# A change to a kernel

A Trainium2 kernel in raw Bass. Each change is traced through the code before it is run; then its result is given, and at the end why.

## The inputs

From the reference program:

~~~python
D_MODEL = 1024
BATCH = 1
SEQ = 256
DEPTH = 2
HEAD_DIM = 64
N_HEADS_A = D_MODEL // (2 * HEAD_DIM)
N_HEADS_B = D_MODEL // (2 * HEAD_DIM)
N_HEADS_C = D_MODEL // (2 * HEAD_DIM)
A_WIDTH = N_HEADS_A * HEAD_DIM
B_WIDTH = N_HEADS_B * HEAD_DIM
HYB_IN = 3 * A_WIDTH + 3 * B_WIDTH + N_HEADS_B
DIFF_QK = 2 * N_HEADS_C * HEAD_DIM
DIFF_V = N_HEADS_C * 2 * HEAD_DIM
D_FF = 2816
CONV_WIDTH = 3
ROPE_THETA = 10000.0
DILATED_PATTERNS = ((128, 1), (512, 4), (2048, 16))
BLOCK_Q = 128
NORM_EPS = 1e-6
SUBLN_EPS = 1e-5
N_EVEN = (DEPTH + 1) // 2
N_ODD = DEPTH // 2
CHUNK = 64
Q_BLOCK = 128
EPS = 1e-6
A_HEADS = 8
A_NOPE = 64
A_ROPE = 32
A_VDIM = 64
A_QLORA = 256
A_KVLORA = 128
B_HEADS = 4
B_DIM = 64
POOL_WINDOWS = (2, 4, 8, 16)
POOL_CH = 64
A_WIDTH_2 = A_HEADS * A_VDIM
B_WIDTH_2 = B_HEADS * B_DIM
C_WIDTH = len(POOL_WINDOWS) * POOL_CH
D_MIX = A_WIDTH_2 + B_WIDTH_2 + C_WIDTH
A_IN = A_QLORA + A_KVLORA + A_ROPE
B_IN = 3 * B_WIDTH_2
D_IN = A_IN + B_IN + C_WIDTH
def setup_inputs(seed=0):
    out = dict(first_inputs(seed))
    for name, value in second_inputs(seed + 1).items():
        if name != "x":
            out[name + "_2"] = value
    return out
def setup_inputs(seed=0):
    import zlib
    import numpy as np
    out = dict(_drawn_inputs(seed))
    spreads = {}
    factors = {'q_norm_g_2': 5.3,
     'kv_norm_g_2': 3.049,
     'final_g_2': 21.821,
     'pool_scale_2': 2.824,
     'b_group_2': 15.222}
    for name, (base, spread) in spreads.items():
        noise = np.random.default_rng([zlib.crc32(name.encode()), seed]).standard_normal(out[name].shape)
        drawn = base * np.exp(spread * noise) if base else spread * noise
        out[name] = __import__('jax').numpy.asarray(drawn.astype(out[name].dtype))
    for name, factor in factors.items():
        out[name] = (out[name] * factor).astype(out[name].dtype)
    return out
~~~

## The kernel

This version passes the check below. Parts that the changes do not touch are left out, as marked.

~~~python
import math
import numpy as np
import concourse.bass as bass
from concourse import mybir
from contextlib import ExitStack
F32 = mybir.dt.float32
F32R = mybir.dt.float32r
ALU = mybir.AluOpType
ACT = mybir.ActivationFunctionType
AX = mybir.AxisListType
P = 128
S = 256
NT = S // P
D = 1024
KT = D // P
HD = 64
DFF = 2816
FT = DFF // P
NFB = FT // 2
NE = 32
NG = 4
EG = NE // NG
DE = 256
LAYERS = 2
CH = 2048
RING = 3
AHEAD = 2
NEG = -1e30
EPS = 1e-6
# ... lines 30 to 33 left out
G0W, G1W, G2W = 416, 512, 512
C_FB = 0
C_HYB = 1
C_HYB_OUT = C_HYB + 12
C_FFN = [C_HYB_OUT + 4, 0]
C_DIFF = C_FFN[0] + 3 * NFB
C_DIFF_OUT = C_DIFF + 12
C_FFN[1] = C_DIFF_OUT + 4
C_LAYER = [C_FFN[1] + 3 * NFB, 0]
C_IN2, C_UQ, C_UKV, C_OUT2, C_ROUTER, C_MOE = 0, 6, 7, 8, 12, 13
C_PER_LAYER = C_MOE + 3 * NE
C_LAYER[1] = C_LAYER[0] + C_PER_LAYER
NCHUNK = C_LAYER[1] + C_PER_LAYER
def _columns(fields):
    at, out = 0, {}
    for name, n in fields:
        out[name] = (at, at + n)
        at += n
# ... lines 52 to 65 stand in the diff
def t_layer(l, j):
    return 6 + 4 * l + j
def build(nc, x, stream, small, const, fgain, out):
    es = ExitStack()
    with es:
        def sb(name, shape, dt=F32):
            return es.enter_context(nc.sbuf_tensor(name, shape, dt))
        def sem(name):
            return es.enter_context(nc.semaphore(name))
        raw = sb("raw", [P, RING, CH])
        wh = sb("w_high", [P, RING, CH], F32R)
        wl = sb("w_low", [P, RING, CH], F32R)
        h = sb("residual", [P, NT, D])
        tok = sb("tok", [P, NT, D])
        xh = sb("x_high", [P, KT, S], F32R)
        xl = sb("x_low", [P, KT, S], F32R)
# ... lines 82 to 103 left out
        gl = sb("hid_low", [P, 2, 2, S], F32R)
# ... lines 105 to 111 stand in the diff
        crs = sb("c_rstd", [P, 4])
        hss = sb("head_ssq", [P, 16])
        hrs = sb("head_rstd", [P, 16])
# ... lines 115 to 128 stand in the diff
        spread = spare_v[:, NT * NG * P:].rearrange("p (g t) -> p g t", g=NG)
        ys = kT[:, 0:4, :].rearrange("p a s -> p (a s)")
        x_over, hid_over = qT[:, 0:4, :].rearrange("p a s -> p (a s)").rearrange("p (k j) -> p k j", k=KT), qT[:, 4, :]
        chunk_over = tok[:, :, :].rearrange("p t d -> p (t d)")
        route_f = sb("route_values", [P, 32])
# ... lines 134 to 152 stand in the diff
        conv_init, conv_ready, silu_ready, hid_ready, g_high, g_low = map(sem, (
            "conv_init", "conv_ready", "silu_ready", "hid_ready", "hid_high_ready", "hid_low_ready"))
        m_silu, m_hid, m_tr, m_high, m_low = map(sem, (
            "expert_silu_ready", "expert_hid_ready", "expert_hid_transposed", "expert_high_ready", "expert_low_ready"))
        zero_ready = sem("zero_ready")
        goh_ready, place_done, pick_ready, spread_done, spread_ready, share_ready, comb_done, route_ready = map(sem, (
            "group_one_hot_ready", "places_done", "pick_ready", "spread_done", "spread_ready", "share_ready",
            "combine_done", "route_ready"))
        gx_done, gx_high, gx_low, ys_ready, sc_done, sc_read = map(sem, (
            "slots_gathered", "slots_high_ready", "slots_low_ready", "group_result_ready", "scatter_done", "scatter_added"))
        over_turn = [sem(f"overflow_turn{l}") for l in range(LAYERS)]
        over_in = [sem(f"overflow_chunk_in{l}") for l in range(LAYERS)]
        c_ssq_ready, c_rstd_ready, c_tok_ready, mla_group, mla_q_copied = map(sem, (
            "c_ssq_ready", "c_rstd_ready", "c_tok_ready", "mla_group_done", "mla_q_copied"))
        z_done, na_ready, ln_ready, sp_ready, cum_done, d_ready, a_ready, spv_done, so_done = map(sem, (
# ... lines 168 to 175 stand in the diff
            return con[:, lo + a:hi if b is None else lo + b]
        def ps(name, a=0, b=None):
            lo, hi = SMALL[name]
            return sml[:, lo + a:hi if b is None else lo + b]
        ident = cs("ident")
# ... lines 181 to 190 stand in the diff
                sync.dma_start(raw[:, u, :], stream[bass.ds(c, 1)].squeeze(0) if not isinstance(c, int) else stream[c])\
                    .then_inc(chunk_in[u], 16)
# ... lines 193 to 199 left out
        def _(pool):
            step = [0]
            def link(ins):
                step[0] += 1
                ins.then_inc(pool_step, 1)
                pool.wait_ge(pool_step, step[0])
# ... lines 206 to 220 stand in the diff
            rms()
            for l in range(LAYERS):
                rms()
                pool.wait_ge(c_ssq_ready, l + 1)
                link(nc.gpsimd.tensor_tensor(msq[:, 0:4], cssq[:, :], cs("inv_c"), ALU.mult))
                link(nc.gpsimd.tensor_scalar(msq[:, 4:8], msq[:, 0:4], 1.0, EPS, ALU.mult, ALU.add))
                nc.gpsimd.tensor_tensor(crs[:, :], msq[:, 4:8], cs("minus_half", 0, 4), ALU.pow).then_inc(c_rstd_ready, 1)
# ... lines 228 to 237 left out
        def _(act):
            step = [0]
            norm = [0]
            def link(ins):
                step[0] += 1
                ins.then_inc(act_step, 1)
                act.wait_ge(act_step, step[0])
            def split(c, off=0):
                if isinstance(off, int) and c + RING * off >= NCHUNK:
                    return
                u = c % RING
                act.wait_ge(chunk_in[u], (off + c // RING) * 16 + 16)
# ... lines 250 to 264 stand in the diff
                for b in range(T_BANKS[q]):
                    act.wait_ge(t_done, T_BASE[q] + b + 1)
                    for k in range(2 * b, min(2 * b + 2, nk)):
                        ins = nc.scalar.activation(dst[:, k, :], B[4 + b][:, (k % 2) * S:(k % 2) * S + S], ACT.Copy,
                                                   scale=gain(k))
# ... lines 270 to 292 left out
            def projections(c0, qk_first, attention):
                for g in range(6):
                    c = c0 + 2 * g
                    split(c + AHEAD)
                    if 1 <= g <= 4:
                        n = qk_first + g - 1
                        qkT_copy(n, (qT, kT)[(g - 1) % 2], 4 * ((g - 1) // 2))
                    split(c + 1 + AHEAD)
                    if g >= 4:
                        copy_v(c + 1, 2 * (g % 2), 512 * (g - 4))
            def plain(c0, n):
                for c in range(c0, c0 + n):
                    split(c + AHEAD)
# ... lines 306 to 343 left out
            def moe(l):
# ... lines 345 to 405 left out
                with act.If(act.value_load(route_i[0:1, 0:1], min_val=0, max_val=1)):
# ... lines 407 to 412 left out
                    nc.scalar.activation(comb[:, 0, :], B[7][:, 0:EG], ACT.Copy).then_inc(turn_is, 1)
                    with act.Fori(0, EG) as e:
# ... lines 415 to 417 left out
                        nc.scalar.activation(hid_over, B[6][:, 0:2 * P], ACT.Copy).then_inc(turn_is, 1)
                    act.wait_ge(turn_is, 3 + 7 * EG)
# ... lines 420 to 433 stand in the diff
            link(nc.scalar.activation(f_w[2], f_w[1], ACT.Exp))
            nc.scalar.activation(f_w[3], f_w[2], ACT.Ln, bias=1.0).then_inc(f_ln, 1)
# ... lines 436 to 444 stand in the diff
            act.wait_ge(lam_sum, 1)
            nc.scalar.activation(lamb[:, 2:4], lamb[:, 0:2], ACT.Exp).then_inc(lam_exp, 1)
# ... lines 447 to 455 stand in the diff
                c0 = C_LAYER[l]
                rms(5 + 2 * l)
                high(t_layer(l, 0), xh, lambda k: ps("norm1_g", l * KT + k, l * KT + k + 1), c0)
                plain(c0, 2)
                act.wait_ge(chunk_used, c0 + 2)
# ... lines 461 to 494 left out
                for s in range(4):
# ... lines 496 to 498 left out
                    nc.scalar.activation(sw[:, s % 2, :], sw[:, s % 2, :], ACT.Ln, bias=1.0).then_inc(ln_ready, 1)
                    act.wait_ge(d_ready, k + 1)
                    nc.scalar.activation(sd[:, s % 2, :], sd[:, s % 2, :], ACT.Exp).then_inc(a_ready, 1)
                act.wait_ge(pool_d, l + 1)
# ... lines 503 to 511 stand in the diff
                act.wait_ge(r_dif, l + 1)
                nc.scalar.activation(rw[:, 13, 0:2], rw[:, 12, 0:2], ACT.Exp).then_inc(r_exp2, 1)
# ... lines 514 to 516 left out
        def _(dve):
            step = [0]
            tt, ts, stt = nc.vector.tensor_tensor, nc.vector.tensor_scalar, nc.vector.scalar_tensor_tensor
            def link(ins):
                step[0] += 1
                ins.then_inc(dve_step, 1)
                dve.wait_ge(dve_step, step[0])
            def split(c, off=0):
                if isinstance(off, int) and c + RING * off >= NCHUNK:
                    return
                u = c % RING
                dve.wait_ge(w_high, off * RING + (c + 1))
                tt(wl[:, u, :], raw[:, u, :], wh[:, u, :].bitcast(F32), ALU.subtract).then_inc(w_low, 1)
            def plain(c0, n):
# ... lines 531 to 539 stand in the diff
                    dve.wait_ge(t_high, T_BASE[q] + b + 1)
                    for k in range(2 * b, min(2 * b + 2, nk)):
                        ins = stt(dst[:, k, :], B[4 + b][:, (k % 2) * S:(k % 2) * S + S], gain(k),
                                  hi[:, k, :].bitcast(F32), ALU.mult, ALU.subtract)
                    ins.then_inc(t_low, 1)
# ... lines 545 to 567 left out
            def attention(first, n, masks, scale, dv, diff, last):
# ... lines 569 to 600 left out
                for a in range(n):
                    if a + 2 < n:
                        scores(a + 2)
# ... lines 604 to 617 stand in the diff
                def tile(f, fi, u, buf):
                    w0 = sml[:, bass.ds(f + cw, 1)]
                    w1 = sml[:, bass.ds(f + (cw + FT), 1)]
                    dve.wait_ge(conv_init, fi + 1)
                    stt(conv[:, u, 1:S], B[4 + u][:, 0:S - 1], w1, conv[:, u, 1:S], ALU.mult, ALU.add)\
                        .then_inc(conv_ready, 1)
                    dve.wait_ge(conv_ready, fi * 2 + 1)
# ... lines 625 to 635 left out
                with dve.Fori(0, (NFB - 1) // 2) as i:
                    for j in range(2):
                        c = c0 + 2 + 3 * j
                        split(c + AHEAD, i * 2)
                        split(c + 1 + AHEAD, i * 2)
                        for u in range(2):
# ... lines 642 to 648 stand in the diff
                wide = lambda j, n: col(j).unsqueeze(2).broadcast_to([P, NT, n])
                io = lambda name, n: cs(name, 0, n).unsqueeze(1).broadcast_to([P, NT, n])
                def one_hot(src, best, eq, at, dst, n):
                    link(tt(A3(eq, n), src, wide(best, n), ALU.is_equal))
# ... lines 653 to 663 stand in the diff
                tt(A3(1, NG), g_log, wide(0, NG), ALU.subtract).then_inc(r_sub, 1)
                dve.wait_ge(place_done, l + 1)
                dve.wait_ge(goh_ready, l + 1)
                at = B[7][:, 128:140]
# ... lines 668 to 707 left out
            def moe(l):
# ... lines 709 to 762 left out
                with dve.If(dve.value_load(route_i[0:1, 0:1], min_val=0, max_val=1)):
# ... lines 764 to 772 left out
                    for half in range(2):
                        for t in range(NT):
                            cols = slice(half * 512, half * 512 + 512)
# ... lines 776 to 803 stand in the diff
            dve.wait_ge(f_ln, 1)
            dve.wait_ge(f_neg, 1)
            link(tt(f_w[5], f_w[4], f_w[3], ALU.add))
            link(nc.vector.memset(f_w[2], 1.0))
            nc.vector.tensor_tensor_scan(f_w[4], f_w[2], f_w[5], 0.0, ALU.mult, ALU.add)\
                .then_inc(negc_ready, 1)
            def projections(c0, qk_first, kinds):
                for g in range(6):
                    c = c0 + 2 * g
                    plain(c, 2)
                    if g < 4:
                        kinds(g, qk_first + g, c + 1, 2 * (g % 2))
# ... lines 816 to 820 left out
            def kinds1(g, n, c, banks):
                rope(n, c, banks, *(("cos_q", "sin_q"), ("cos_k", "sin_k"))[g % 2])
            projections(C_HYB, 0, kinds0)
# ... lines 824 to 833 stand in the diff
            dve.wait_ge(lam_exp, 1)
            link(tt(lamb[:, 5:6], lamb[:, 3:4], lamb[:, 2:3], ALU.subtract))
# ... lines 836 to 844 left out
            for t in range(NT):
# ... lines 846 to 855 stand in the diff
                c0 = C_LAYER[l]
# ... lines 857 to 909 left out
                for t in range(NT):
                    for r in range(2):
                        o, f = (w.rearrange("p (j r d) -> p j r d", j=2, r=2)[:, :, r, :]
                                for w in (tok[:, t, 768:1024], ps("pool_scale", l * 256, l * 256 + 256)))
# ... lines 914 to 923 stand in the diff
            gained(9, 2)
        @block.tensor
        def _(pe):
            mm = nc.tensor.matmul
            def product(o, ah, al, bh, bl, start, stop, **kw):
# ... lines 929 to 949 stand in the diff
                    for k in range(2 * b, min(2 * b + 2, nk)):
                        for t in range(NT):
                            at = (k % 2) * S + t * P
                            ins = nc.tensor.transpose(B[4 + b][:, at:at + P], src[:, t, k * P:(k + 1) * P], ident)
                    ins.then_inc(t_done, 1)
            def ready(q):
                pe.wait_ge(t_low, T_BASE[q + 1])
            def qk_transposes(n, width=P):
                for t in range(NT):
# ... lines 959 to 961 left out
                    for j in range(4):
# ... lines 963 to 976 stand in the diff
                def scores(a):
# ... lines 978 to 1006 left out
                for a in range(n):
                    if a + 2 < n:
                        scores(a + 2)
# ... lines 1010 to 1036 stand in the diff
                    pe.wait_ge(w_low, off * RING + (c + 1))
# ... lines 1038 to 1048 stand in the diff
                        c = c0 + 2 + 3 * j
                        for u in range(2):
                            up(i * 4 + (f0 + 2 + 2 * j + u), u, c + u, i * 2)
                        pe.wait_ge(g_low, i * 4 + (f0 + 2 * j + 2))
                        down(c + 2, i * 2, j, False)
                pe.wait_ge(g_low, f0 + FT)
                down(c0 + 3 * NFB - 1, 0, 0, True)
            def moe(l):
# ... lines 1057 to 1079 left out
                def up(e, c, off, g, between=None):
                    for j in range(2):
                        s = (c + j) % RING
                        pe.wait_ge(w_low, off * RING + (c + j + 1))
                        if j == 0 and e is not None:
                            pe.wait_ge(m_hid, e)
                        for kk in range(4):
                            k = 4 * j + kk
                            x_of = slice((g % 2) * P, (g % 2 + 1) * P)
                            ins = product(B[4][:, :], xh[:, k, x_of], xl[:, k, x_of],
                                          wh[:, s, kk * 512:(kk + 1) * 512], wl[:, s, kk * 512:(kk + 1) * 512],
                                          k == 0, k == KT - 1)
                        ins.then_inc(chunk_used, 1)
                        if j == 0 and between is not None:
                            between()
# ... lines 1095 to 1156 left out
                with pe.If(pe.value_load(route_i[0:1, 0:1], min_val=0, max_val=1)):
# ... lines 1158 to 1170 left out
                    with pe.Fori(0, EG) as e:
# ... lines 1172 to 1184 left out
                        for half in range(2):
                            for k in range(2):
                                lo = k * D + half * 512
# ... lines 1188 to 1191 left out
                    for half in range(2):
                        for t in range(NT):
# ... lines 1194 to 1216 stand in the diff
            pe.wait_ge(qkT_ready, 8)
            pe.wait_ge(negc_ready, 1)
# ... lines 1219 to 1249 stand in the diff
                    if j == 0:
                        transposes(t_layer(l, 1), c_tok, 2 * l + 2, 3, c_tok_ready)
# ... lines 1252 to 1254 left out
                pe.wait_ge(w_low, c0 + C_UQ + 1)
# ... lines 1256 to 1311 left out
                for g in range(4):
                    r = slice((g % 2) * HD, (g % 2 + 1) * HD)
                    lo = SMALL["pool_w"][0] + l * 2 * HD + (g // 2) * HD
                    for t in range(NT):
                        at = t * P + (g // 2) * HD
                        ins = mm(B[5 if g % 2 else 7][:, at:at + HD], dT[r, g // 2, t * P:(t + 1) * P],
# ... lines 1318 to 1336 stand in the diff
    f = np.float32
    con = np.zeros((P, CONST_N), f)
    def put(name, a):
        lo, hi = CONST[name]
        con[0:a.shape[0], lo:hi] = a.reshape(a.shape[0], hi - lo)
# ... lines 1342 to 1384 left out
    put("inv_c", np.tile(np.array([1 / 256, 1 / 128] * 2, f), (P, 1)))
# ... lines 1386 to 1390 left out
    def put(c, part):
        part = part.reshape(P, -1)
        out[c, :, 0:part.shape[1]] = part
    def columns(c, w, groups):
        for lo, hi in groups:
# ... lines 1396 to 1411 left out
        up, down = a["ffn_w_up"][l], a["ffn_w_down"][l]
# ... lines 1413 to 1417 left out
        c0 = C_LAYER[l]
# ... lines 1419 to 1431 left out
def _small(a):
    small = np.zeros((P, SMALL_N), np.float32)
    def put(name, part):
        lo, hi = SMALL[name]
        small[0:part.shape[0], lo:hi] = part.reshape(part.shape[0], hi - lo)
    def columns(w):
        return w.reshape(-1, P).T
    def rows(w):
        return np.broadcast_to(w.reshape(1, -1), (P, w.size))
# ... lines 1441 to 1444 left out
    put("c_g", columns(np.concatenate([a["q_norm_g_2"], a["kv_norm_g_2"]], axis=1)))
    put("subln", columns(a["diff_subln"]))
# ... lines 1447 to 1453 stand in the diff
    return small
# ... lines 1455 to 1469 left out
~~~

## The check

Each version is built for the chip and then run in the instruction-level simulator with its race detector on. The run must end, and the outputs must be finite and agree with the reference within bounds. A version can fail by a data race, a semaphore race, a deadlock, NaN or inf, wrong values, a read of memory that it has not written, or a refusal by the build. The simulator fills memory that was never written with NaN and refuses most reads of bytes that still belong to an earlier tile. The race detector takes semaphore waits and drains, with what follows from them, as order. Queue order serves between TensorE's matmuls and transposes, except in the row-tile case below; on another engine it does not order a compute instruction's write after an earlier compute instruction's read, whatever the distance. It also counts as data races, when nothing orders them, two engines on one PSUM bank and 32-partition quadrant, reads included; two matmuls from different row tiles of one tiling mode into one bank and quadrant; and two Pool instructions in which different Q7 cores both read or both write the same 16 partitions, the cores being counted from each operand's start partition. A wait on an engine's compute instruction covers its earlier compute instructions. Most reads of SBUF or PSUM bytes last written under another tensor's name are refused, padding included.

## Change 1, to the kernel above

~~~diff
--- before.py
+++ after.py
@@ -52,14 +52,16 @@
     return out, at
 SMALL, SMALL_N = _columns([
     ("attn_g", 2 * KT), ("ffn_g", 2 * KT), ("norm1_g", 2 * KT), ("norm2_g", 2 * KT), ("c_g", 2 * 3),
-    ("subln", 1), ("conv_b", 2 * FT), ("conv_w", 2 * 3 * FT), ("b_f", 1), ("router_b", 2 * (NG + NE)),
+    ("subln", 1), ("conv_b", 2 * FT), ("conv_w", 2 * 3 * FT), ("b_f", 1), ("router_b", 2),
     ("pool_scale", 2 * 256), ("lam", 4 * HD), ("pool_w", 2 * 2 * HD)])
 CONST, CONST_N = _columns([
-    ("ident", P), ("upper", P), ("ones", P), ("dilated", 384), ("causal", 384), ("chunked", 384),
+    ("ident", P), ("ones", P), ("minus_half", 16), ("upper", P), ("dilated", 384), ("causal", 384), ("chunked", 384),
     ("strict", 384), ("cos_q", NT * HD), ("sin_q", NT * HD), ("cos_k", NT * HD), ("sin_k", NT * HD),
     ("cos_m", NT * 32), ("sin_m", NT * 32), ("pool", 4 * 384), ("sel", 8 * P), ("iota", 8), ("iota64", 8),
-    ("minus_half", 16), ("inv_c", 4),
+    ("inv_c", 4),
     ("before", P), ("slot", P), ("chunk_of", 24)])
+CONST_HEAD = CONST["minus_half"][1]
+N_FB = KT * 8
 T_BANKS = [4, 4, 4, 4, 4, 4] + [4, 2, 4, 4] * LAYERS
 T_BASE = [sum(T_BANKS[:q]) for q in range(len(T_BANKS) + 1)]
 T_L0, T_L0O, T_F0, T_L1, T_L1O, T_F1 = range(6)
@@ -105,7 +107,7 @@
         sml = sb("small_sb", [P, SMALL_N])
         con = sb("const_sb", [P, CONST_N])
         fg = sb("final_gain", [P, D])
-        ssq = sb("ssq", [P, NT])
+        ssq = sb("ssq", [P, NT, 2])
         rstd = sb("rstd", [P, NT])
         msq = sb("msq", [P, 16])
         cssq = sb("c_ssq", [P, 4])
@@ -115,14 +117,14 @@
         gain_sub = sb("gain_sub", [P, 1])
         lamb = sb("lam", [P, 8])
         lamw = sb("lam_work", [P, HD])
-        f_tok = sb("forget_tok", [P, NT, 8])
         spare_c, spare_s = (a[0:8, :, :].rearrange("p t d -> p (t d)") for a in (c_tok, sm))
         f_w = [s[:, i * S:(i + 1) * S] for s, i in ((spare_c, 1), (spare_c, 2), (spare_s, 0), (spare_s, 1),
                                                     (spare_c, 0), (spare_s, 2))]
         spare_q = qk_tok[:, :, :].rearrange("p t d -> p (t d)")
         rw = spare_q[:, 0:384].rearrange("p (j n) -> p j n", j=24)
+        rbig = spare_q[:, 512:512 + NT * NE].rearrange("p (t n) -> p t n", t=NT)
         rl = spare_q[:, 384:384 + NT * (NG + NE)].rearrange("p (t n) -> p t n", t=NT)
-        rbig = spare_q[:, 512:512 + NT * NE].rearrange("p (t n) -> p t n", t=NT)
+        rT = spare_q[0:NG + NE, 640:640 + S]
         comb = sb("combine", [P, NG, EG])
         spare_v = v[:, :, :].rearrange("p t d -> p (t d)")
         pick = spare_v[:, 0:NT * NG * P].rearrange("p (t g j) -> p t g j", t=NT, g=NG)
@@ -134,19 +136,18 @@
         route_i = sb("route_integers", [P, 32], mybir.dt.int32)
         zero = sb("zero", [P, 512], F32R)
         B = [es.enter_context(nc.psum_tensor(f"bank{i}", [P, 512], F32)) for i in range(8)]
-        x_in, const_in, small_in, fg_in, out_done = map(sem, ("x_in", "const_in", "small_in", "fg_in", "out_done"))
+        x_in, head_in, const_in, small_in, fg_in, out_done = map(sem, (
+            "x_in", "const_head_in", "const_in", "small_in", "fg_in", "out_done"))
         chunk_in = [sem(f"chunk_in{i}") for i in range(RING)]
         w_high, w_low, chunk_used = map(sem, ("w_high_ready", "w_low_ready", "chunk_used"))
         ssq_ready, rstd_ready, tok_ready = map(sem, ("ssq_ready", "rstd_ready", "tok_ready"))
         pool_step = sem("pool_step")
         t_done, t_high, t_low = map(sem, ("t_done", "t_high_ready", "t_low_ready"))
-        h_ready = sem("h_ready")
+        h_ready, bank_done = sem("h_ready"), sem("bank_done")
         dve_step, act_step = sem("dve_step"), sem("act_step")
         qk_tok_ready, qk_tr, qkT_ready, v_ready = map(sem, ("qk_tok_ready", "qk_transposed", "qkT_ready", "v_ready"))
         rope_ready = sem("rope_ready")
-        f_done, f_tok_ready, f_trans, f_z, f_neg, f_ln, negc_ready = map(sem, (
-            "forget_done", "forget_tok_ready", "forget_transposed", "forget_z_ready", "forget_neg_ready",
-            "forget_ln_ready", "neg_c_ready"))
+        f_z, f_neg, f_ln, negc_ready = map(sem, ("forget_z_ready", "forget_neg_ready", "forget_ln_ready", "neg_c_ready"))
         s_done, nm_ready, p_ready, p_tr, pT_ready, pv_done, o_done = map(sem, (
             "scores_done", "neg_max_ready", "probs_ready", "probs_transposed", "probsT_ready", "pv_done", "o_done"))
         hss_ready, hrs_ready, lam_sum, lam_exp = map(sem, ("head_ssq_ready", "head_rstd_ready", "lam_sum", "lam_exp"))
@@ -168,8 +169,8 @@
             "stick_z_done", "stick_na_ready", "stick_ln_ready", "stick_sp_ready", "stick_cum_done",
             "stick_d_ready", "stick_a_ready", "stick_pv_done", "stick_o_done"))
         pool_d, pool_dT, pool_y = map(sem, ("pool_d_done", "pool_dT_ready", "pool_y_done"))
-        r_done, r_sub, r_exp, r_dif, r_exp2, comb_ready = map(sem, (
-            "router_done", "router_sub_ready", "router_exp_ready", "router_dif_ready", "router_exp2_ready", "combine_ready"))
+        r_biased, r_done, r_sub, r_exp, r_dif, r_exp2, comb_ready = map(sem, (
+            "router_biased", "router_done", "router_sub_ready", "router_exp_ready", "router_dif_ready", "router_exp2_ready", "combine_ready"))
         block = es.enter_context(nc.Block())
         def cs(name, a=0, b=None):
             lo, hi = CONST[name]
@@ -181,10 +182,12 @@
         @block.sync
         def _(sync):
             sync.dma_start(h[:, :, :], x.rearrange("(t p) d -> p t d", p=P)).then_inc(x_in, 16)
-            sync.dma_start(con[:, :], const).then_inc(const_in, 16)
+            sync.dma_start(con[:, 0:CONST_HEAD], const[:, 0:CONST_HEAD]).then_inc(head_in, 16)
+            sync.dma_start(raw[:, C_FB, 0:N_FB], stream[C_FB][:, 0:N_FB]).then_inc(chunk_in[C_FB], 16)
             sync.dma_start(sml[:, :], small).then_inc(small_in, 16)
-            for c in range(RING):
+            for c in range(1, RING):
                 sync.dma_start(raw[:, c, :], stream[c]).then_inc(chunk_in[c], 16)
+            sync.dma_start(con[:, CONST_HEAD:], const[:, CONST_HEAD:]).then_inc(const_in, 16)
             sync.dma_start(fg[:, :], fgain[0]).then_inc(fg_in, 16)
             def load(c, u):
                 sync.wait_ge(w_low, c - RING + 1)
@@ -206,15 +209,19 @@
             def power(dst, src, n, scale, eps, ready):
                 link(nc.gpsimd.tensor_scalar(msq[:, 0:n], src, scale, eps, ALU.mult, ALU.add))
                 nc.gpsimd.tensor_tensor(dst, msq[:, 0:n], cs("minus_half", 0, n), ALU.pow).then_inc(ready, 1)
-            pool.wait_ge(const_in, 16)
-            norm = [0]
+            pool.wait_ge(head_in, 16)
+            tiles = [0]
             def rms():
-                pool.wait_ge(ssq_ready, 2 * norm[0] + 2)
-                norm[0] += 1
-                power(rstd[:, :], ssq[:, :], NT, 1.0 / D, EPS, rstd_ready)
+                for t in range(NT):
+                    tiles[0] += 1
+                    pool.wait_ge(ssq_ready, tiles[0])
+                    link(nc.gpsimd.tensor_scalar(msq[:, t:t + 1], ssq[:, t, 0:1], ssq[:, t, 1:2], EPS, ALU.add, ALU.add))
+                    nc.gpsimd.tensor_tensor(rstd[:, t:t + 1], msq[:, t:t + 1], cs("minus_half", 0, 1), ALU.pow)\
+                        .then_inc(rstd_ready, 1)
             rms()
             rms()
             rms()
+            pool.wait_ge(const_in, 16)
             pool.wait_ge(hss_ready, 1)
             power(hrs[:, :], hss[:, :], 16, 1.0 / P, SUB_EPS, hrs_ready)
             rms()
@@ -250,15 +257,19 @@
                 if c >= RING or not isinstance(off, int):
                     act.wait_ge(chunk_used, off * RING + (c - RING + 1))
                 nc.scalar.activation(wh[:, u, :], raw[:, u, :], ACT.Copy).then_inc(w_high, 1)
-            def rms(residual):
-                for t in range(NT):
-                    if residual:
-                        act.wait_ge(h_ready, 2 * (residual - 1) + t + 1)
-                    elif t == 0:
+            def rms(additions, by_half=False):
+                order = [(t, half) for half in range(2) for t in range(NT)] if by_half else \
+                    [(t, half) for t in range(NT) for half in range(2)]
+                for i, (t, half) in enumerate(order):
+                    if additions:
+                        act.wait_ge(h_ready, 4 * (additions - 1) + i + 1)
+                    elif i == 0:
                         act.wait_ge(x_in, 16)
-                    nc.scalar.activation(tok[:, t, :], h[:, t, :], ACT.Square,
-                                         accum_out=ssq[:, t:t + 1]).then_inc(ssq_ready, 1)
-                norm[0] += 1
+                    cols = slice(half * 512, half * 512 + 512)
+                    ins = nc.scalar.activation(tok[:, t, cols], h[:, t, cols], ACT.Square, scale=float(D) ** -0.5,
+                                               accum_out=ssq[:, t, half:half + 1])
+                    if half:
+                        ins.then_inc(ssq_ready, 1)
             def high(q, dst, gain, free):
                 act.wait_ge(chunk_used, free) if free else None
                 nk = dst.shape[1]
@@ -420,14 +431,14 @@
                     for half in range(2):
                         ins = nc.scalar.activation(ys[:, half * 512:(half + 1) * 512], B[half][:, :], ACT.Copy)
                     ins.then_inc(turn_is, 1)
-            split(0)
-            split(1)
             rms(0)
-            act.wait_ge(const_in, 16)
+            act.wait_ge(chunk_in[C_FB], 16)
+            nc.scalar.activation(wh[:, C_FB, 0:N_FB], raw[:, C_FB, 0:N_FB], ACT.Copy).then_inc(w_high, 1)
             act.wait_ge(small_in, 16)
             high(T_L0, xh, lambda k: ps("attn_g", k, k + 1), 0)
+            split(1)
             split(AHEAD)
-            act.wait_ge(f_trans, 1)
+            act.wait_ge(chunk_used, C_FB + 1)
             nc.scalar.activation(f_w[0], B[4][0:8, 0:S], ACT.Identity,
                                  bias=sml[0:8, SMALL["b_f"][0]:SMALL["b_f"][1]]).then_inc(f_z, 1)
             act.wait_ge(f_neg, 1)
@@ -436,9 +447,10 @@
             projections(C_HYB, 0, 0)
             softmaxes(0, 16, 1.0)
             high(T_L0O, xh, one, C_HYB_OUT)
-            plain(C_HYB_OUT, 4)
-            rms(1)
+            plain(C_HYB_OUT, 3)
+            rms(1, True)
             high(T_F0, xh, lambda k: ps("ffn_g", k, k + 1), C_FFN[0])
+            split(C_FFN[0] - 1 + AHEAD)
             glu(0)
             rms(2)
             high(T_L1, xh, lambda k: ps("attn_g", KT + k, KT + k + 1), C_DIFF)
@@ -447,9 +459,10 @@
             projections(C_DIFF, 4, 0)
             softmaxes(16, 16, 1.0)
             high(T_L1O, xh, lambda k: gain_sub[:, 0:1], C_DIFF_OUT)
-            plain(C_DIFF_OUT, 4)
-            rms(3)
+            plain(C_DIFF_OUT, 3)
+            rms(3, True)
             high(T_F1, xh, lambda k: ps("ffn_g", KT + k, KT + k + 1), C_FFN[1])
+            split(C_FFN[1] - 1 + AHEAD)
             glu(1)
             rms(4)
             for l in range(LAYERS):
@@ -503,9 +516,10 @@
                 nc.scalar.activation(dT[:, :, :], B[6][:, :].rearrange("p (a s) -> p a s", a=2), ACT.Copy)\
                     .then_inc(pool_dT, 1)
                 high(t_layer(l, 2), xh, one, c0 + C_OUT2)
-                plain(c0 + C_OUT2, 4)
-                rms(6 + 2 * l)
+                plain(c0 + C_OUT2, 3)
+                rms(6 + 2 * l, True)
                 high(t_layer(l, 3), xh, lambda k: ps("norm2_g", l * KT + k, l * KT + k + 1), c0 + C_ROUTER)
+                split(c0 + C_ROUTER - 1 + AHEAD)
                 plain(c0 + C_ROUTER, 1)
                 act.wait_ge(r_sub, l + 1)
                 nc.scalar.activation(rw[:, 2, 0:8], rw[:, 1, 0:8], ACT.Exp).then_inc(r_exp, 1)
@@ -531,9 +545,12 @@
                 for c in range(c0, c0 + n):
                     split(c + AHEAD)
             def normed(n):
-                dve.wait_ge(rstd_ready, n + 1)
-                for t in range(NT):
-                    ts(tok[:, t, :], h[:, t, :], rstd[:, t:t + 1], None, ALU.mult).then_inc(tok_ready, 1)
+                dve.wait_ge(rstd_ready, 2 * n + 1)
+                ts(tok[:, 0, :], h[:, 0, :], rstd[:, 0:1], None, ALU.mult).then_inc(tok_ready, 1)
+                dve.wait_ge(rstd_ready, 2 * n + 2)
+                for half in range(2):
+                    cols = slice(half * 512, half * 512 + 512)
+                    ts(tok[:, 1, cols], h[:, 1, cols], rstd[:, 1:2], None, ALU.mult).then_inc(tok_ready, 1)
             def low(q, dst, hi, gain):
                 nk = dst.shape[1]
                 for b in range(T_BANKS[q]):
@@ -604,14 +621,23 @@
                     if a + 1 < n:
                         probs(a + 1)
                     outputs(a)
-            def residual(c_of_half):
+            banks_read = [0]
+            def add_bank(t, half, c):
+                if c is None:
+                    banks_read[0] += 1
+                    dve.wait_ge(bank_done, banks_read[0])
+                else:
+                    dve.wait_ge(chunk_used, c + 1)
+                cols = slice(half * 512, half * 512 + 512)
+                tt(h[:, t, cols], h[:, t, cols], B[2 * half + t][:, :], ALU.add).then_inc(h_ready, 1)
+            def out_projection(c0):
+                split(c0 + AHEAD)
+                split(c0 + 1 + AHEAD)
                 for half in range(2):
-                    dve.wait_ge(chunk_used, c_of_half[half] + 1)
-                    for t in range(NT):
-                        cols = slice(half * 512, half * 512 + 512)
-                        ins = tt(h[:, t, cols], h[:, t, cols], B[2 * half + t][:, :], ALU.add)
-                        if half:
-                            ins.then_inc(h_ready, 1)
+                    add_bank(0, half, None)
+                    add_bank(1, half, c0 + 2 * half + 1)
+                    if half == 0:
+                        split(c0 + 2 + AHEAD)
             def glu(l):
                 c0 = C_FFN[l]
                 cw = SMALL["conv_w"][0] + l * 3 * FT
@@ -642,7 +668,9 @@
                             tile(i * 4 + (2 + 2 * j + u), i * 4 + (f0 + 2 + 2 * j + u), u, (1 + j) % 2)
                         split(c + 2 + AHEAD, i * 2)
                 plain(c0 + 3 * NFB - 1, 1)
-                residual([c0 + 3 * NFB - 1] * 2)
+                c = c0 + 3 * NFB - 1
+                for t, half in ((0, 0), (0, 1), (1, 0), (1, 1)):
+                    add_bank(t, half, c if t and half else None)
             def route(l):
                 A3 = lambda j, n: rw[:, j, 0:NT * n].rearrange("p (t e) -> p t e", t=NT)
                 col = lambda j: rw[:, j, 0:NT]
@@ -653,11 +681,12 @@
                     link(stt(A3(eq, n), A3(eq, n), -64.0, io("iota", n), ALU.mult, ALU.add))
                     link(nc.vector.tensor_reduce(col(at), A3(eq, n), AX.X, ALU.min))
                     return tt(A3(dst, n), io("iota64", n), wide(at, n), ALU.is_equal)
+                dve.wait_ge(chunk_used, C_LAYER[l] + C_ROUTER + 1)
+                n = NG + NE
+                bias = sml[0:n, SMALL["router_b"][0] + l:SMALL["router_b"][0] + l + 1]
+                ts(rT, B[7][0:n, 0:S], bias, None, ALU.add).then_inc(r_biased, 1)
                 dve.wait_ge(r_done, l + 1)
-                n = NG + NE
-                for t in range(NT):
-                    ins = tt(rl[:, t, :], B[7][:, t * n:(t + 1) * n], ps("router_b", l * n, l * n + n), ALU.add)
-                link(ins)
+                link(nc.vector.tensor_copy(rl, B[7][:, S:S + NT * n].rearrange("p (t n) -> p t n", t=NT)))
                 g_log = rl[:, :, 0:NG]
                 link(nc.vector.tensor_reduce(col(0), g_log, AX.X, ALU.max))
                 one_hot(g_log, 0, 3, 4, 5, NG).then_inc(goh_ready, 1)
@@ -776,28 +805,28 @@
                             ins = tt(h[:, t, cols], h[:, t, cols], B[((5, 7), (2, 3))[half][t]][:, :], ALU.add)
                     ins.then_inc(turn_is, 1)
                     dve.wait_ge(turn_is, 6 + 7 * EG)
-                nc.vector.engine_nop().then_inc(h_ready, 2)
+                nc.vector.engine_nop().then_inc(h_ready, 4)
             def gained(n, ready):
-                dve.wait_ge(rstd_ready, n + 1)
                 dve.wait_ge(fg_in, 16 * ready)
                 for t in range(NT):
-                    stt(h[:, t, :], h[:, t, :], rstd[:, t:t + 1], fg[:, :], ALU.mult, ALU.mult).then_inc(h_ready, 1)
+                    dve.wait_ge(rstd_ready, 2 * n + t + 1)
+                    stt(h[:, t, :], h[:, t, :], rstd[:, t:t + 1], fg[:, :], ALU.mult, ALU.mult).then_inc(h_ready, 2)
             nc.vector.memset(zero[:, :].bitcast(F32), 0.0).then_inc(zero_ready, 1)
-            split(0)
+            dve.wait_ge(x_in, 16)
+            normed(0)
+            dve.wait_ge(w_high, C_FB + 1)
+            tt(wl[:, C_FB, 0:N_FB], raw[:, C_FB, 0:N_FB], wh[:, C_FB, 0:N_FB].bitcast(F32), ALU.subtract).then_inc(w_low, 1)
+            dve.wait_ge(head_in, 16)
+            dve.wait_ge(small_in, 16)
+            low(T_L0, xl, xh, lambda k: ps("attn_g", k, k + 1))
             split(1)
-            dve.wait_ge(const_in, 16)
-            dve.wait_ge(small_in, 16)
-            dve.wait_ge(x_in, 16)
+            split(AHEAD)
             for j in range(2):
                 lo = SMALL["lam"][0] + 2 * j * HD
                 link(nc.vector.tensor_tensor_reduce(lamw[:, :], sml[:, lo:lo + HD], sml[:, lo + HD:lo + 2 * HD], 1.0, 0.0,
                                                     ALU.mult, ALU.add, lamb[:, j:j + 1]))
             ts(gain_sub[:, :], ps("subln"), 1.0 - LAM_INIT, None, ALU.mult).then_inc(lam_sum, 1)
-            normed(0)
-            low(T_L0, xl, xh, lambda k: ps("attn_g", k, k + 1))
-            split(AHEAD)
-            dve.wait_ge(f_done, 1)
-            nc.vector.tensor_copy(f_tok[:, :, :], B[5][:, 0:16].rearrange("p (t e) -> p t e", t=NT)).then_inc(f_tok_ready, 1)
+            dve.wait_ge(const_in, 16)
             dve.wait_ge(f_z, 1)
             stt(f_w[1], f_w[0], -1.0, f_w[0], ALU.mult, ALU.min).then_inc(f_neg, 1)
             link(ts(f_w[4], f_w[0], -1.0, 0.0, ALU.mult, ALU.max))
@@ -824,10 +853,10 @@
             attention(0, 16, lambda a: "dilated" if a < 8 else "causal", 1.0, HD, False, 0)
             nc.vector.engine_nop().then_inc(tok_ready, 2)
             low(T_L0O, xl, xh, one)
-            plain(C_HYB_OUT, 4)
-            residual([C_HYB_OUT + 1, C_HYB_OUT + 3])
+            out_projection(C_HYB_OUT)
             normed(1)
             low(T_F0, xl, xh, lambda k: ps("ffn_g", k, k + 1))
+            split(C_FFN[0] - 1 + AHEAD)
             glu(0)
             normed(2)
             low(T_L1, xl, xh, lambda k: ps("attn_g", KT + k, KT + k + 1))
@@ -846,10 +875,10 @@
                 o = tok[:, t, :].rearrange("p (a d) -> p a d", a=8)
                 tt(o, o, hrs[:, 8 * t:8 * t + 8].unsqueeze(2).broadcast_to([P, 8, P]), ALU.mult).then_inc(tok_ready, 1)
             low(T_L1O, xl, xh, lambda k: gain_sub[:, 0:1])
-            plain(C_DIFF_OUT, 4)
-            residual([C_DIFF_OUT + 1, C_DIFF_OUT + 3])
+            out_projection(C_DIFF_OUT)
             normed(3)
             low(T_F1, xl, xh, lambda k: ps("ffn_g", KT + k, KT + k + 1))
+            split(C_FFN[1] - 1 + AHEAD)
             glu(1)
             gained(4, 1)
             for l in range(LAYERS):
@@ -914,10 +943,10 @@
                         ins = tt(o, B[5 if r else 7][:, t * P:(t + 1) * P].rearrange("p (j d) -> p j d", j=2), f, ALU.mult)
                     ins.then_inc(tok_ready, 1)
                 low(t_layer(l, 2), xl, xh, one)
-                plain(c0 + C_OUT2, 4)
-                residual([c0 + C_OUT2 + 1, c0 + C_OUT2 + 3])
+                out_projection(c0 + C_OUT2)
                 normed(6 + 2 * l)
                 low(t_layer(l, 3), xl, xh, lambda k: ps("norm2_g", l * KT + k, l * KT + k + 1))
+                split(c0 + C_ROUTER - 1 + AHEAD)
                 plain(c0 + C_ROUTER, 1)
                 route(l)
                 moe(l)
@@ -929,21 +958,47 @@
                 mm(o, ah, bh, start=start, stop=False, **kw)
                 mm(o, ah, bl, start=False, stop=False, **kw)
                 return mm(o, al, bh, start=False, stop=stop, **kw)
-            def group(c0, n, banks, width, kt=4, k_all=KT, a=(xh, xl), at=0, off=0):
+            def group(c0, n, banks, width, q=None, done=None):
+                kt = KT // n
                 for j in range(n):
                     u = (c0 + j) % RING
-                    pe.wait_ge(w_low, off * RING + (c0 + j + 1))
+                    pe.wait_ge(w_low, c0 + j + 1)
                     for t in range(NT):
                         for kk in range(kt):
                             k = j * kt + kk
-                            ins = product(banks[t], a[0][:, k, t * P:(t + 1) * P], a[1][:, k, t * P:(t + 1) * P],
+                            if q is not None and t == 0 and k % 2 == 0:
+                                pe.wait_ge(t_low, T_BASE[q] + k // 2 + 1)
+                            ins = product(banks[t], xh[:, k, t * P:(t + 1) * P], xl[:, k, t * P:(t + 1) * P],
                                           wh[:, u, kk * width:(kk + 1) * width], wl[:, u, kk * width:(kk + 1) * width],
-                                          k == 0, k == n * kt - 1)
+                                          k == 0, k == KT - 1)
+                        if done is not None and j == n - 1 and t < NT - 1:
+                            ins.then_inc(done, 1)
                     ins.then_inc(chunk_used, 1)
                     yield j
+            def narrow(c, width, o):
+                u = c % RING
+                pe.wait_ge(w_low, c + 1)
+                for k in range(KT):
+                    lo = k * width
+                    ins = product(o[0:width, 0:S], wh[:, u, lo:lo + width], wl[:, u, lo:lo + width], xh[:, k, :], xl[:, k, :],
+                                  k == 0, k == KT - 1)
+                ins.then_inc(chunk_used, 1)
             def run(steps):
                 for _ in steps:
                     pass
+            def normed_transposes(q):
+                n = toks[0]
+                toks[0] += 3
+                pe.wait_ge(tok_ready, n + 1)
+                for t in range(NT):
+                    for b in range(T_BANKS[q]):
+                        if t and b % 2 == 0:
+                            pe.wait_ge(tok_ready, n + 2 + b // 2)
+                        for k in (2 * b, 2 * b + 1):
+                            at = (k % 2) * S + t * P
+                            ins = nc.tensor.transpose(B[4 + b][:, at:at + P], tok[:, t, k * P:(k + 1) * P], ident)
+                        if t:
+                            ins.then_inc(t_done, 1)
             def transposes(q, src, need, nk=KT, sem=None):
                 pe.wait_ge(tok_ready if sem is None else sem, need)
                 for b in range(T_BANKS[q]):
@@ -963,14 +1018,14 @@
                         ins = nc.tensor.transpose(B[6 + t][0:width, j * P:(j + 1) * P],
                                                   qk_tok[:, t, j * width:(j + 1) * width], ident)
                     ins.then_inc(qk_tr, 1)
-            def projections(c0, n0):
+            def projections(c0, n0, q):
                 for g in range(6):
                     if g in (2, 3):
                         pe.wait_ge(qk_tok_ready, 2 * (n0 + g - 2) + 2)
                     if g in (4, 5):
                         pe.wait_ge(qk_tok_ready, 2 * (n0 + g - 2) + 2)
                     b = 2 * (g % 2)
-                    for j in group(c0 + 2 * g, 2, [B[b][:, :], B[b + 1][:, :]], 512):
+                    for j in group(c0 + 2 * g, 2, [B[b][:, :], B[b + 1][:, :]], 512, q if g == 0 else None):
                         if j == 0 and 1 <= g <= 4:
                             qk_transposes(n0 + g - 1)
             def attention(first, n, operands, v_of, dv, forget=None):
@@ -1010,27 +1065,30 @@
                     if a + 1 < n:
                         turn(a + 1)
                     values(a)
-            def out_projection(c0):
+            def out_projection(c0, q):
                 for half in range(2):
-                    run(group(c0 + 2 * half, 2, [B[2 * half][:, :], B[2 * half + 1][:, :]], 512))
+                    run(group(c0 + 2 * half, 2, [B[2 * half][:, :], B[2 * half + 1][:, :]], 512, None if half else q,
+                              bank_done))
             def clear():
                 for i in range(4):
                     mm(B[i][:, :], zero[:, 0:P], zero[:, :], start=True, stop=False, skip_group_check=True)
             def down(c, off, buf, last):
                 u = c % RING
                 pe.wait_ge(w_low, off * RING + (c + 1))
-                for half in range(2):
-                    for t in range(NT):
+                for t in range(NT):
+                    for half in range(2):
                         for k in range(2):
                             lo = k * D + half * 512
                             ins = product(B[2 * half + t][:, :], gh[:, buf, k, t * P:(t + 1) * P],
                                           gl[:, buf, k, t * P:(t + 1) * P], wh[:, u, lo:lo + 512], wl[:, u, lo:lo + 512],
                                           False, last and k == 1, skip_group_check=True)
+                        if last and not (t and half):
+                            ins.then_inc(bank_done, 1)
                 ins.then_inc(chunk_used, 1)
             def glu(l):
                 c0 = C_FFN[l]
                 f0 = l * FT
-                def up(fi, u, c, off):
+                def up(fi, u, c, off, q=None):
                     if u is not None and (not isinstance(off, int) or c >= c0 + 2):
                         pe.wait_ge(hid_ready, fi - 1)
                     s = c % RING
@@ -1038,11 +1096,13 @@
                     for g in range(2):
                         for k in range(KT):
                             lo = k * 2 * P + g * P
+                            if q is not None and g == 0 and k % 2 == 0:
+                                pe.wait_ge(t_low, T_BASE[q] + k // 2 + 1)
                             ins = product(B[4 + u][:, g * S:(g + 1) * S], wh[:, s, lo:lo + P], wl[:, s, lo:lo + P],
                                           xh[:, k, :], xl[:, k, :], k == 0, k == KT - 1)
                     ins.then_inc(chunk_used, 1)
                 clear()
-                up(f0, 0, c0, 0)
+                up(f0, 0, c0, 0, (T_F0, T_F1)[l])
                 up(f0 + 1, 1, c0 + 1, 0)
                 with pe.Fori(0, (NFB - 1) // 2) as i:
                     for j in range(2):
@@ -1194,23 +1254,16 @@
                             ins = mm(B[((5, 7), (2, 3))[half][t]][:, :], spread[:, 0, t * P:(t + 1) * P],
                                      ys[:, half * 512:(half + 1) * 512], start=True, stop=True)
                     ins.then_inc(turn_is, 1)
-            pe.wait_ge(const_in, 16)
+            pe.wait_ge(head_in, 16)
             pe.wait_ge(zero_ready, 1)
             toks = [0]
             def tokens_ready():
                 toks[0] += 2
                 return toks[0]
-            transposes(T_L0, tok, tokens_ready())
+            normed_transposes(T_L0)
             ready(T_L0)
-            run(group(C_FB, 1, [B[5][:, 0:8], B[5][:, 8:16]], 8, kt=KT))
-            mm(B[5][:, 16:24], zero[:, 0:P], zero[:, 0:8], start=True, stop=True).then_inc(f_done, 1)
-            def forget_transposes():
-                pe.wait_ge(f_tok_ready, 1)
-                for t in range(NT):
-                    ins = nc.tensor.transpose(B[4][0:8, t * P:(t + 1) * P], f_tok[:, t, :], ident)
-                ins.then_inc(f_trans, 1)
-            forget_transposes()
-            projections(C_HYB, 0)
+            narrow(C_FB, 8, B[4])
+            projections(C_HYB, 0, None)
             def head_rows(a):
                 r = (a % 2) * HD
                 return qT[r:r + HD, a // 2, :], kT[r:r + HD, a // 2, :]
@@ -1219,31 +1272,26 @@
             pe.wait_ge(v_ready, 4)
             attention(0, 16, head_rows, lambda a, t: v[:, t, a * HD:(a + 1) * HD], HD,
                       lambda a: con[0:8, CONST["sel"][0] + (a - 8) * P:CONST["sel"][0] + (a - 7) * P] if a >= 8 else None)
+            pe.wait_ge(const_in, 16)
             transposes(T_L0O, tok, tokens_ready())
-            ready(T_L0O)
-            out_projection(C_HYB_OUT)
-            transposes(T_F0, tok, tokens_ready())
-            ready(T_F0)
+            out_projection(C_HYB_OUT, T_L0O)
+            normed_transposes(T_F0)
             glu(0)
-            transposes(T_L1, tok, tokens_ready())
-            ready(T_L1)
-            projections(C_DIFF, 4)
+            normed_transposes(T_L1)
+            projections(C_DIFF, 4, T_L1)
             pe.wait_ge(qkT_ready, 16)
             pe.wait_ge(v_ready, 8)
             attention(16, 16, head_rows, lambda a, t: v[:, t, (a // 2) * P:(a // 2 + 1) * P], P)
             transposes(T_L1O, tok, tokens_ready())
-            ready(T_L1O)
-            out_projection(C_DIFF_OUT)
-            transposes(T_F1, tok, tokens_ready())
-            ready(T_F1)
+            out_projection(C_DIFF_OUT, T_L1O)
+            normed_transposes(T_F1)
             glu(1)
             for l in range(LAYERS):
                 c0 = C_LAYER[l]
                 n = 8 + 5 * l
                 vr = 8 + 6 * l
-                transposes(t_layer(l, 0), tok, tokens_ready())
-                ready(t_layer(l, 0))
-                run(group(c0, 2, [B[0][:, 0:G0W], B[1][:, 0:G0W]], G0W))
+                normed_transposes(t_layer(l, 0))
+                run(group(c0, 2, [B[0][:, 0:G0W], B[1][:, 0:G0W]], G0W, t_layer(l, 0)))
                 run(group(c0 + 2, 2, [B[2][:, :], B[3][:, :]], G1W))
                 pe.wait_ge(c_tok_ready, 2 * l + 2)
                 for j in group(c0 + 4, 2, [B[0][:, :], B[1][:, :]], G2W):
@@ -1318,19 +1366,21 @@
                                  sml[r, lo:lo + HD], start=True, stop=True)
                 ins.then_inc(pool_y, 1)
                 transposes(t_layer(l, 2), tok, tokens_ready())
-                ready(t_layer(l, 2))
-                out_projection(c0 + C_OUT2)
-                transposes(t_layer(l, 3), tok, tokens_ready())
+                out_projection(c0 + C_OUT2, t_layer(l, 2))
+                normed_transposes(t_layer(l, 3))
                 ready(t_layer(l, 3))
-                w = NG + NE
-                run(group(c0 + C_ROUTER, 1, [B[7][:, 0:w], B[7][:, w:2 * w]], w, kt=KT))
-                mm(B[7][:, 100:108], zero[:, 0:P], zero[:, 0:8], start=True, stop=True).then_inc(r_done, 1)
+                n = NG + NE
+                narrow(c0 + C_ROUTER, n, B[7])
+                pe.wait_ge(r_biased, l + 1)
+                for t in range(NT):
+                    ins = nc.tensor.transpose(B[7][:, S + t * n:S + (t + 1) * n], rT[:, t * P:(t + 1) * P], ident[0:n, 0:n])
+                ins.then_inc(r_done, 1)
                 moe(l)
         @block.sync
         def _(sync):
-            sync.wait_ge(h_ready, 10)
+            sync.wait_ge(h_ready, 20)
             sync.dma_start(fg[:, :], fgain[1]).then_inc(fg_in, 16)
-            sync.wait_ge(h_ready, 20)
+            sync.wait_ge(h_ready, 40)
             sync.dma_start(out.rearrange("(t p) d -> p t d", p=P), h[:, :, :]).then_inc(out_done, 16)
             sync.wait_ge(out_done, 16)
 def _constants():
@@ -1447,7 +1497,7 @@
     put("conv_b", columns(a["ffn_conv_b"]))
     put("conv_w", columns(a["ffn_conv_w"]))
     put("b_f", a["hyb_b_f"].reshape(-1, 1))
-    put("router_b", rows(np.concatenate([a["b_group_2"], a["b_expert_2"]], axis=1)))
+    put("router_b", np.concatenate([a["b_group_2"], a["b_expert_2"]], axis=1).T)
     put("pool_scale", rows(a["pool_scale_2"]))
     put("lam", rows(a["diff_lambda"]))
     put("pool_w", a["pool_w_2"].reshape(2, 2, 2, HD, HD).transpose(2, 3, 0, 1, 4).reshape(P, -1))
~~~

### Trace

1. Hunks in order.
- `router_b` shrinks to 2 columns. `CONST` is reordered and `CONST_HEAD` = 128+128+16 = 272. `N_FB` = 64.
- `ssq` becomes [P,2,2].
- `f_tok` goes. `rT` is added as `spare_q[0:36, 640:896]`.
- New semaphores `head_in`, `bank_done`, `r_biased`; three forget semaphores go.
- Sync: `con` loads in two DMAs, and chunk 0 loads 64 columns only.
- Pool `rms` works per tile with a pointer scalar; the `const_in` wait moves later.
- ACT `rms` works in halves; ACT waits and `split` calls move.
- DVE: `normed` (3 increments), `add_bank`, `out_projection`, `route`, `gained`, the prologue.
- PE: `group`, `narrow`, `normed_transposes`, `down` order, per-bank `t_low` waits, router transposes in B[7].
- Final waits 20 and 40; host layout of `router_b`.

2. Do the counts agree? `h_ready` gains 4 per addition: four `add_bank` calls, `engine_nop` with 4, or `gained` 2+2. Additions 1 to 4 give 16 and `gained(4, 1)` gives 20. Two layers give 16 more, 36, and `gained(9, 2)` gives 40. Both sync waits match. `ssq_ready` and `rstd_ready` gain 2 per norm. `tok_ready` gains 3 per `normed` and `toks[0] += 3` follows it; the attention outputs keep 2. `bank_done` gains 2 per out projection (one per group, at j=1, t=0) and 3 per `down` with `last`. DVE waits 2 and 3 times. No instruction carries two increments, since t=0 takes `done` and t=1 takes `chunk_used`.

3. Is the `by_half` order right? DVE adds (t0,h0), (t1,h0), (t0,h1), (t1,h1). ACT's list with `by_half` is the same and waits 4(a−1)+i+1. After `glu` both sides use (0,0), (0,1), (1,0), (1,1). Pool's wait on `ssq_ready` for tile t covers both halves of that tile, because half 1 comes later on ACT.

4. `add_bank(0, 0, None)` reads B[0] while PE still writes B[1]; these are different banks. `bank_done` fires on the k=7 product of t=0, the last write of B[0]. `clear()` rewrites B[0..3] after `normed_transposes` waited on `tok_ready`, which DVE raises after all four adds. Closed by that wait.

5. Do the splits stay in chunk order without a cycle? ACT: `plain(C_HYB_OUT, 3)` splits c0+2..c0+4. The last needs `chunk_used` ≥ c0+2, reached after the first group. Then come `rms` and `high`, with `free` = c0+4 = `C_FFN[0]`, then `split(c0+5)`. DVE splits c0+2 and c0+3, adds half 0, splits c0+4, and splits c0+5 after `low`. PE's second group needs `w_low` for c0+2 and c0+3, both issued before the adds. `up(f0+1)` needs c0+5, which follows `low` and needs nothing later from PE. No cycle forms.

6. Does the Square into `tok` overtake PE's transposes of `tok`? `h_ready` follows `bank_done`, which follows those transposes on PE. `normed` writes `tok[:, 0]` after `rstd_ready` 2n+1, which follows both ACT writes of tile 0; tile 1 waits 2n+2. The next `ssq` write follows the next `h_ready`, hence `normed`, hence Pool's reads. The `msq` write of the next norm follows the same chain.

7. PSUM in `normed_transposes`. Bank 4+b gets t=0 first and t=1 later; `t_done` fires on the last write of each bank. ACT reads B[4+b] while PE writes B[5+b], and DVE reads after `t_high`. In `glu`, `up(f0, 0, ...)` writes B[4] after `t_low` ≥ base+1, which is DVE's read of B[4]. `up(f0+1)` writes B[5] after all four waits. `qk_transposes` writes B[6] and B[7]. With `q` at g=0 the waits reach base+4 at k=6, and the first call is at g=1. With `None`, `ready(T_L0)` precedes.

8. Forget path. `narrow(C_FB, 8, B[4])` reads columns 0:64 of `wh` and `wl` slot 0, exactly those written. ACT reads B[4] after `chunk_used` ≥ 1. Chunk 3 reloads `raw` slot 0 after `w_low` ≥ 1. Later writes to B[4] come after `negc_ready`, which follows `f_z`.

9. Router. `ts(rT, B[7][0:n, 0:S], bias, ...)` waits for `chunk_used` and has one PSUM input on 36 partitions. PE writes B[7][:, 256:328] after `r_biased`, and DVE copies after `r_done`. `rw` 0:384, `rl` 384:456, `rbig` 512:576 and `rT` 640:896 do not overlap. The size of `qk_tok` is left out; `qk_transposes` reads 4×128 columns per tile, which implies 1024. The host array is [36, 2], matching `bias`.

10. Who reads `con` beyond column 272, and after which wait? ACT lost `act.wait_ge(const_in, 16)`. Its printed reads are `sml`, after `small_in`; `one` is left out, and its first use follows `f_neg`, which DVE raises after `dve.wait_ge(const_in, 16)`. DVE's rope tables and masks follow that wait. PE reads `sel` in `attention` before its own `pe.wait_ge(const_in, 16)`. It has waited on `negc_ready`, which DVE raises after the `const_in` wait, so the order carries over. Pool reads `minus_half` after `head_in` and `inv_c` after `const_in`. The two DMAs write disjoint columns.

11. Removed waits on ACT. The old `act.wait_ge(f_trans, 1)` is replaced in step 8. The bias read of `sml` follows `small_in`. `gain_sub` and `lamb` still come through `lam_sum`.

12. Same-engine neighbours on DVE. `add_bank` writes `h`, and `normed` reads it after the chain through ACT and Pool. `rT` lies in `qk_tok`, whose earlier readers are PE transposes, ahead of `chunk_used`. In layer 1 the `rT` write and the `rl` write follow layer 0's readers through `moe` and `h_ready`. `gained` writes `h[:, t]` after `rstd_ready` 2n+t+1, which follows ACT's reads of tile t. In `out_projection`, `xh` is overwritten only after `free`, and `xl` after `t_high`.

13. The new Pool instruction. `tensor_scalar(msq[:, t:t+1], ssq[:, t, 0:1], ssq[:, t, 1:2], EPS, add, add)` has all operands in SBUF starting at partition 0, so each core keeps its 16 partitions. The Trainium skill, page "GPSIMD Engine Reference", states that core k owns partitions 16k to 16k+15. On pointer scalars for this engine the Trainium skill does not say; the operand is fp32 [128,1] in SBUF. The value is sum((h/32)²) over both halves plus EPS, which is the mean square plus EPS. `accum_out` is now a 2-D slice of a 3-D tile, still [128,1].

14. Semaphore meeting points. `h_ready` jumps by 2 in `gained` and by 4 after `moe`. ACT's `rms(5)` waits 17, 18, 19, 20: values 17 and 19 are first met by the jumps to 18 and 20, each from one DVE increment in queue order. 18 covers tile 0 and 20 covers tile 1, as the order requires. After `moe`, `rms(7)` waits 25 to 28, all met by the single jump from 24 to 28. The old code met 2(r−1)+1 by a jump of 2 in the same manner, and only DVE increments this semaphore. `chunk_in[0]` takes 16 from the short load, and the next load waits on `w_low`.

15. Accumulation in `narrow` and `group`. Each has `start` on its first product in its bank. The router transposes write columns 256:328 after the group has been read. With float32r and 36 output partitions, `start` clears two quadrants and the writes stay inside them.

16. Weighing. Counts, cycles, bank use and first reads close on printed lines. The riskiest new access is PE's read of `sel` ahead of its own `const_in` wait, closed by `pe.wait_ge(negc_ready, 1)` behind `dve.wait_ge(const_in, 16)`. Remaining risk lies in builder checks on float32r matmuls with 8 or 36 stationary columns and in the left-out `moe` lines. The version is expected to pass.

Verdict before the run: it passes the check (chance of passing: 66 in 100).

### Result

The version passed the check.

## Why change 1 passed

A near version failed with a data race:

~~~text
PsumBankConflict: PSUM bank conflict (core 0): PE WRITE(bank7) and the earlier DVE READ(bank7) both use PSUM bank 7, partitions 0-31, and nothing orders them: the earlier instruction is DVE instruction #872 and engine PE is only synchronized with DVE instructions through #871.
Prior Instruction I-4182 : DVE TensorTensor out=[dt.float32@qk_tok_set+16:[[1024, 128], [1, 8]]] in=[dt.float32@bank7_set+256:[[512, 128], [36, 2], [1, 4]], dt.float32@qk_tok_set:[[1024, 128], [1, 2], [0, 4]]] op=AluOpType.subtract  update:S[router_sub_ready]++1
[cut]
~~~

From that version to this one:

~~~diff
--- before.py
+++ after.py
@@ -124,4 +124,5 @@
         rw = spare_q[:, 0:384].rearrange("p (j n) -> p j n", j=24)
         rbig = spare_q[:, 512:512 + NT * NE].rearrange("p (t n) -> p t n", t=NT)
+        rl = spare_q[:, 384:384 + NT * (NG + NE)].rearrange("p (t n) -> p t n", t=NT)
         rT = spare_q[0:NG + NE, 640:640 + S]
         comb = sb("combine", [P, NG, EG])
@@ -686,5 +687,5 @@
                 ts(rT, B[7][0:n, 0:S], bias, None, ALU.add).then_inc(r_biased, 1)
                 dve.wait_ge(r_done, l + 1)
-                rl = B[7][:, S:S + NT * n].rearrange("p (t n) -> p t n", t=NT)
+                link(nc.vector.tensor_copy(rl, B[7][:, S:S + NT * n].rearrange("p (t n) -> p t n", t=NT)))
                 g_log = rl[:, :, 0:NG]
                 link(nc.vector.tensor_reduce(col(0), g_log, AX.X, ALU.max))
~~~

The weakest place is the router's use of B[7], which now holds the narrow product, the transposed logits and later PE results. The check's rule, which the Trainium skill page "PSUM — Partial Sum Buffer" also states, is that two engines on one bank and 32-partition quadrant need an ordering wait, whatever the columns.

Waits on `chunk_used`, `r_biased`, `r_done` and `goh_ready` keep the hand-overs up to PE's next write of B[7] ordered. DVE reads `B[7][0:n, 0:S]` after `chunk_used`. PE transposes into columns 256:328 after `pe.wait_ge(r_biased, l + 1)`. DVE then runs `link(nc.vector.tensor_copy(rl, B[7][:, S:S + NT * n]...))` after `r_done`, so the logits leave the bank in one instruction ahead of `goh_ready`, and `g_log` is read from SBUF.

The near version made `rl` a view of B[7]. Its message names DVE's subtract I-4182, reading `bank7_set+256` and raising `router_sub_ready`; that is `tt(A3(1, NG), g_log, wide(0, NG), ALU.subtract)`, issued after the increment of `goh_ready`. PE was synchronized only through DVE #871, and the subtract is #872. The PE write is cut from the message; it is likely the one behind `place_done`, read as `B[7][:, 128:140]`, in left-out lines. The kernel before the change was protected the same way: its bias add moved the logits to `rl` in SBUF before `goh_ready`. Behaviour on the chip: not run.

The trace in hindsight. The forecast was right. Steps 2, 7 and 9 carried it; the counts 20 and 40 recount correctly. Step 9 noted that DVE copies after `r_done` but did not ask what orders PE's next write of B[7] after DVE's last read, which is the hazard the near version hit; step 16 called the `sel` read the riskiest access and did not name this hazard. Steps 8, 9, 10 and 12 rested partly on left-out lines (PE attention, the size of `qk_tok`, `one`, `moe`). The message confirms the row of 1024 for `qk_tok`. The pass settles, for the build and simulator only, the 8- and 36-column float32r matmuls and Pool's pointer scalar.

To carry over. When a change moves a small result into a PSUM bank that PE soon reuses, find the last DVE or ACT read of that bank and check that it comes no later than the increment PE waits on; disjoint columns do not separate them.
